# A change to a kernel

A Trainium2 kernel in raw Bass. Each change is traced through the code before it is run; then its result is given, and at the end why.

## The inputs

From the reference program:

~~~python
D_MODEL = 1024
BATCH = 1
SEQ = 128
DEPTH = 2
DEC_BATCH = 1
DEC_SEQ = 256
PAST_LEN = 128
GRID_W = 64
N_HEADS = 4
DK = D_MODEL // 8
DV = D_MODEL // 4
DK_TOT = N_HEADS * DK
DV_TOT = N_HEADS * DV
GATE_RANK = 16
GATE_TAU = 16.0
CHUNK = 64
N_GLA = (DEPTH + 1) // 2
N_MLSTM = DEPTH // 2
GLA_IN = 2 * DK_TOT + 2 * DV_TOT + 2 * GATE_RANK
MLSTM_IN = 2 * DK_TOT + 2 * DV_TOT + 4 * N_HEADS
N_GROUPS = 4
EXPERTS_PER_GROUP = 8
N_EXPERTS = N_GROUPS * EXPERTS_PER_GROUP
D_EXPERT = D_MODEL // 4
TOP_K_IN_GROUP = 2
DN_ALPHA = (2.0 * DEPTH) ** 0.25
DN_BETA = (8.0 * DEPTH) ** -0.25
LN_EPS = 1e-5
kernel_name = "hybrid_gla_mlstm_hmoe_diffusion_step"
F32 = jnp.float32
~~~

The reference program's inputs, by name, type and shape:

~~~text
x_prompt: float32 [1, 128, 1024]
x_sample: float32 [1, 256, 1024]
state_gla_S: float32 [1, 1, 2, 4, 128, 256]
state_mlstm_C: float32 [1, 1, 2, 4, 128, 256]
state_mlstm_n: float32 [1, 1, 2, 4, 128]
state_mlstm_m: float32 [1, 1, 2, 4]
c: float32 [1, 1024]
c_ctx: float32 [1024]
gla_w_in: float32 [1, 1024, 3104]
gla_w_gate: float32 [1, 2, 16, 512]
gla_b_gate: float32 [1, 2, 512]
gla_norm_g: float32 [1, 1024]
gla_w_out: float32 [1, 1024, 1024]
mlstm_w_in: float32 [1, 1024, 3088]
mlstm_b_gates: float32 [1, 4, 4]
mlstm_norm_g: float32 [1, 1024]
mlstm_w_out: float32 [1, 1024, 1024]
adaln_w: float32 [2, 1024, 6144]
adaln_b: float32 [2, 6144]
ln_g: float32 [2, 2, 1024]
ln_b: float32 [2, 2, 1024]
moe_w_group: float32 [2, 1024, 4]
moe_b_group: float32 [2, 4]
moe_w_expert: float32 [2, 1024, 32]
moe_b_expert: float32 [2, 32]
moe_w_gate: float32 [2, 32, 1024, 256]
moe_w_up: float32 [2, 32, 1024, 256]
moe_w_down: float32 [2, 32, 256, 1024]
~~~

## The kernel

This version passes the check below. Parts that the changes do not touch are left out, as marked.

~~~python
from contextlib import ExitStack
import numpy as np
import concourse.bass as bass
from concourse import mybir
F32 = mybir.dt.float32
BF16 = mybir.dt.bfloat16
I32 = mybir.dt.int32
ALU = mybir.AluOpType
ACT = mybir.ActivationFunctionType
AX = mybir.AxisListType.X
P = 128
D = 1024
KD = D // P
DEPTH = 2
N_CTX, N_LAT = 128, 256
N = N_CTX + N_LAT
NT = N // P
GRID_W = 64
H = 4
DK, DV = 128, 256
MV = DV // P
RANK = 16
TAU = 16.0
CH = 64
NCH = N // CH
NGRP, EPG = 4, 8
NE = NGRP * EPG
DE = 256
FE = DE // P
EPS = 1e-5
ALPHA = (2.0 * DEPTH) ** 0.25
CAP = 64
# ... lines 33 to 39 stand in the diff
CT = 4
# ... lines 41 to 53 stand in the diff
GROUP = {what: n for n, what in enumerate(ORDER)}
EXP_AT = [GROUP["exp", l, 0] for l in range(DEPTH)]
N_GROUPS = [EXP_AT[l] + NE for l in range(DEPTH)]
MOD_BANK = {(0, 0): 2, (0, 1): 3, (0, 2): 4, (1, 0): 2, (1, 1): 3, (1, 2): 6}
AFTER = ((0, 3), (1, 0), (1, 3))
OUT_W = (256, 128, 128)
OUT_CHUNKS = [(j, c) for j in range(3) for c in range(OUT_W[j] // P)]
# ... lines 61 to 73 left out
        for lat, d, s, n, more in chain_steps(dirs):
# ... lines 75 to 80 left out
def backbone_step(nc, A, O):
    ctx = ExitStack()
    with ctx:
        def sb(name, shape, dt=F32):
            return ctx.enter_context(nc.sbuf_tensor(name, shape, dt))
        def sem(name):
# ... lines 87 to 113 stand in the diff
        ones = sb("ones", [P, P])
        onesb = sb("onesb", [P, P], BF16)
        trib = sb("trib", [P, P], BF16)
        rowsel = sb("rowsel", [H, H, P])
        causal = sb("causal", [P, 2, NT, P])
        keep = sb("keep", [P, N])
        fresh = sb("fresh", [H, N])
        slot_f = sb("slot_f", [P, NS])
# ... lines 122 to 129 stand in the diff
        def part(stage, *dims):
            size = int(np.prod(dims))
            a = taken[stage]
            taken[stage] += size
            assert taken[stage] <= REGION, (stage, taken)
# ... lines 135 to 137 left out
            if len(dims) == 3:
                v = v.rearrange("p (a b c) -> p a b c", a=dims[0], b=dims[1])
            if len(dims) == 4:
                v = v.rearrange("p (a b c d) -> p a b c d", a=dims[0], b=dims[1], c=dims[2])
            return v
        oT = part("mix", KD, N)
# ... lines 144 to 151 stand in the diff
        rT = part("mix", 2, MV, N)
        ktok = part("mix", 2, NT, P)
        am = sb("am", [P, 2, N])
        st = part("mix", 4, 2, DV)
        wgate = st.rearrange("p a b c -> p (a b c)")[0:2 * RANK, 0:2 * H * DK].rearrange("p (a b) -> p a b", a=2)
# ... lines 157 to 168 left out
        rows = [part("mix", 2, N) for _ in range(7)]
# ... lines 170 to 189 left out
        sg = part("moe", DE)
        hid = part("moe", DE)
        hidT = part("moe", FE, G * CAP)
        xs = part("moe", KD, G * CAP)
        lgt = part("moe", NT, NGRP + NE)
        R = {n: sb("r_" + n, [P, NT]) for n in ("gmax", "gpm", "gsum", "gw", "m1", "m2", "pm", "dd", "den", "w1", "w2", "s1", "s2")}
# ... lines 196 to 202 left out
        mb = sb("mb", [P, NT, NE], BF16)
        cnt = sb("cnt", [P, NE])
        cums = sb("cums", [P, NE])
# ... lines 206 to 236 stand in the diff
                  [N_PJ_L0 + 1 + PJ_HEAD * (h + 1) + 6 * h for h in range(H)]]
        block = ctx.enter_context(nc.Block())
        @block.sync
        def _(sp):
            sp.dma_start(cT[:, :, :], A["cT"]).then_inc(S["c_in"], 16)
            def load(g, src, widths=(PIECE,) * 3):
                for j in range(3):
                    if g >= G:
                        sp.wait_ge(used[j], g - G + 1)
                    sp.dma_start(ring[:, g % G, j, 0:widths[j]], src(j)).then_inc(landed[g % G][j], 16)
# ... lines 247 to 255 stand in the diff
                    load(g, lambda j: A["w_in"][(l * H + n) * 3 + j])
                    continue
                if what == "out":
                    at = (0, OUT_W[0] * KD, (OUT_W[0] + OUT_W[1]) * KD)
                    load(g, lambda j: A["w_out"][l * G_OUT + n, :, at[j]:at[j] + OUT_W[j] * KD],
# ... lines 261 to 264 left out
                g0 = g
                if l == 0:
                    sp.wait_ge(S["heads_done"], 1)
                    sp.dma_start(st0[:, :, :], A["st_ml"]).then_inc(S["state_in"], 16)
                assert g0 % G == 0
                p0 = l * NE // G
# ... lines 271 to 273 left out
                def up_weights(i):
                    for u in range(G):
                        sp.wait_ge(used[0], G * i + (g0 + u - G + 1))
                        bring(i, u, 0)
                    if isinstance(i, int) and i == 0:
                        sp.wait_ge(used[1], g0)
                    else:
                        sp.wait_ge(S["gu_ready"], i + p0)
                    for u in range(G):
                        bring(i, u, 1)
                def down_weights(i):
                    for u in range(G):
                        if isinstance(i, int) and i == 0:
                            sp.wait_ge(used[2], g0 + u - G + 1)
                        else:
                            sp.wait_ge(S["dn_ready"], G * i + (l * NE + u - G + 1))
# ... lines 290 to 292 left out
                up_weights(1)
                with sp.Fori(2, NE // G) as i:
                    up_weights(i)
# ... lines 296 to 314 stand in the diff
            sp.wait_ge(S["y_out"], 16 * KD // 2)
        @block.gpsimd
        def _(pool):
            steps = [0]
            def own(ins):
                steps[0] += 1
                ins.then_inc(S["pool_step"], 1)
                pool.wait_ge(S["pool_step"], steps[0])
            ready = lambda ins: ins.then_inc(S["consts"], 1)
# ... lines 324 to 330 left out
            pool.dma_start(wgate[0:RANK, 0, :], A["wgate"][0]).then_inc(S["wgate_in"], 16)
            pool.dma_start(wgate[RANK:2 * RANK, 1, :], A["wgate"][1]).then_inc(S["wgate_in"], 16)
            own(pool.memset(ident[:, :], 0.0))
            ready(pool.affine_select(out=ident[:, :], in_=ident[:, :], compare_op=ALU.not_equal, fill=1.0,
                                     base=0, pattern=[[-1, P]], channel_multiplier=1))
            own(pool.memset(trib[:, :], 1.0))
            ready(pool.affine_select(out=trib[:, :], in_=trib[:, :], compare_op=ALU.is_gt, fill=0.0,
                                     base=0, pattern=[[1, P]], channel_multiplier=-1))
            own(pool.memset(rowsel[:, :, :], 0.0))
            ready(pool.affine_select(out=rowsel[:, :, :], in_=rowsel[:, :, :], compare_op=ALU.not_equal, fill=1.0,
                                     base=0, pattern=[[-1, H], [0, P]], channel_multiplier=1))
            own(pool.memset(causal[:, :, :, :], 1.0))
            own(pool.affine_select(out=causal[:, 0], in_=causal[:, 0], compare_op=ALU.is_ge, fill=0.0,
                                   base=0, pattern=[[0, NT], [1, P]], channel_multiplier=-1))
            own(pool.affine_select(out=causal[:, 1], in_=causal[:, 1], compare_op=ALU.is_ge, fill=0.0,
                                   base=0, pattern=[[0, NT], [-1, P]], channel_multiplier=1))
            ready(pool.affine_select(out=causal[:, 0, :, CH:P], in_=causal[:, 0, :, CH:P], compare_op=ALU.is_ge, fill=0.0,
                                     base=-CH, pattern=[[0, NT], [0, CH]], channel_multiplier=1))
            ready(pool.affine_select(out=causal[:, 1, :, 0:CH], in_=causal[:, 1, :, 0:CH], compare_op=ALU.is_ge, fill=0.0,
                                     base=CH - 1, pattern=[[0, NT], [0, CH]], channel_multiplier=-1))
# ... lines 351 to 356 left out
            for k in range(EPG):
                ins = pool.memset(ramp[:, k:k + 1], float(EPG - k))
            ready(ins)
            for j in range(MAXJ):
                ins = pool.memset(jcap[:, j, :], float(CAP * (j + 1)))
# ... lines 362 to 370 stand in the diff
                    pool.wait_ge(S["fin_state"], l * H + h + 1)
                    for d in range(2):
                        dst = (O["new_S"] if l == 0 else O["new_C"])[d, h]
                        pool.dma_start(dst, sfin[:, h % 2, d, :]).then_inc(out_state[h % 2], 16)
                if l == 0:
                    pool.wait_ge(S["z_ready"], 2 * KD)
                    own(pool.memset(wgt, 0.0))
                    for y in range(4):
                        pool.dma_start(wgt[:, :, 32 * y:32 * y + H], A["wgt"][y]).then_inc(S["wgt_in"], 16)
# ... lines 380 to 383 left out
            for b in range(2):
                pool.wait_ge(out_state[b], 16 * DEPTH * H)
        @block.tensor
        def _(pe):
# ... lines 388 to 395 left out
            def mm(out, lhsT, rhs, start, stop):
                ins = pe.matmul(out, lhsT, rhs, start=start, stop=stop, skip_group_check=True)
                if read_pieces and start and not stop:
                    ins.then_inc(used[read_pieces.pop()], 1)
# ... lines 400 to 404 left out
            def mod_piece(l, i):
                r, k = divmod(i, KD)
                w = piece(GROUP["mod", l, i // 3], i % 3).rearrange("p (c n) -> p c n", c=CT)
                b = bank[MOD_BANK[l, r]]
                for c in range(CT):
                    ins = pe.matmul(b[c * P // CT:(c + 1) * P // CT, :], scT[:, k, :], w[:, c, :],
                                    start=k == 0, stop=k == KD - 1, skip_group_check=True)
                    if c == 0 and read_pieces:
                        ins.then_inc(used[read_pieces.pop()], 1)
                ins.then_inc(used[i % 3], 1)
# ... lines 415 to 620 left out
            def out_projection(l, begun):
                pe.wait_ge(S["o_ready"], (l + 1) * H)
                for c in range(KD):
                    j, at = OUT_CHUNKS[c % len(OUT_CHUNKS)]
# ... lines 625 to 638 left out
            def route(l):
# ... lines 640 to 646 left out
                ins.then_inc(S["rt_ready"], 1)
# ... lines 648 to 653 left out
                pe.wait_ge(S["assign"], l + 1)
# ... lines 655 to 659 left out
                ins.then_inc(S["ranks"], 1)
            def gather(l):
                for q in range(2):
                    pe.wait_ge(S["slots"], 2 * l + q + 1)
                    for k in range(KD):
                        b = pj()
# ... lines 666 to 680 stand in the diff
                        if sig is not None and k == (j + 1) * KD // 2 - 1:
                            ins.then_inc(sig, 1)
                return ins
            def turn_hidden(sig):
                for f in range(FE):
                    ins = pe.transpose(bank[3][:, f * P:(f + 1) * P], hid[:, f * P:(f + 1) * P], ident[:, :])
                ins.then_inc(sig, 1)
            def down(u, sig):
                w = ring[:, u, 2, :].rearrange("p (f n) -> p f n", f=FE)
                for k in range(KD):
                    for f in range(FE):
                        ins = pe.matmul(bank[4 + u][:, k * CAP:(k + 1) * CAP], w[:, f, k * P:(k + 1) * P],
                                        hidT[:, f, u * CAP:(u + 1) * CAP], start=f == 0, stop=f == FE - 1, skip_group_check=True)
                ins.then_inc(sig, 1)
            def experts(l):
                g0 = EXP_AT[l]
                p0 = l * NE // G
                assert not read_pieces
                at = lambda i: i * 16 + 16 * (g0 // G + 1)
                def up_first(i):
                    pe.wait_ge(S["xs_ready"], i + (p0 + 1))
                    if not (isinstance(i, int) and p0 + i == 0):
                        pe.wait_ge(S["hid_ready"], i + p0)
                    for u in range(G):
                        pe.wait_ge(landed[u][0], at(i))
                    up_half(0, used[0])
                def up_second(i):
                    for u in range(G):
                        pe.wait_ge(landed[u][1], at(i))
                    up_half(1).then_inc(S["gu_ready"], 1)
                def turn_step(i):
                    pe.wait_ge(S["hid_ready"], i + (p0 + 1))
                    pe.sem_inc(used[1], G)
                    turn_hidden(S["ht_ready"])
                def down_step(i):
                    pe.wait_ge(S["ht_sb"], i + (p0 + 1))
                    if not (isinstance(i, int) and p0 + i == 0):
                        pe.wait_ge(S["ya_done"], i + p0)
                        pe.wait_ge(S["yd_done"], i + p0)
                    if not (isinstance(i, int) and i == 0):
                        pe.sem_inc(used[2], G)
                    for u in range(G):
                        pe.wait_ge(landed[u][2], at(i))
# ... lines 724 to 730 left out
                with pe.Fori(2, NE // G) as i:
                    up_first(i)
                    turn_step(i - 1)
# ... lines 734 to 758 stand in the diff
                    for q in range(2):
                        b = pj()
                        for k in range(4):
                            ins = pe.transpose(b[:, k * P:(k + 1) * P], yg[:, 4 * q + k, c * P:(c + 1) * P], ident[:, :])
# ... lines 763 to 784 left out
            for l in range(DEPTH):
                if l == 0:
                    for i in range(9):
                        mod_piece(0, i)
                    pe.wait_ge(S["consts"], N_CONST)
# ... lines 790 to 799 left out
                    pe.wait_ge(S["wgate_in"], 32)
# ... lines 801 to 805 left out
                else:
                    mod_turn(1, 2)
                    pe.wait_ge(S["wgt_in"], 64)
# ... lines 809 to 813 left out
                for n in range(PJ_HEAD):
                    project(l, 0, n)
                    if l == 0 and n in (2, 5):
                        mod_piece(0, 12 + n // 3)
                if l == 0:
# ... lines 819 to 826 stand in the diff
                        for d in range(2):
                            for t in range(NT):
                                i = (y * 2 + d) * NT + t
                                pe.transpose(bank[7][:, i * H:(i + 1) * H], r[0:H, d, t * P:(t + 1) * P], ident[0:H, 0:H])
# ... lines 831 to 833 left out
                    ins.then_inc(S["colps"], 1)
                    pe.wait_ge(S["colsb"], 1)
# ... lines 836 to 841 stand in the diff
                pe.sem_inc(S["heads_done"], 1)
                out_projection(l, begun)
# ... lines 844 to 850 left out
        def _(act):
# ... lines 852 to 854 left out
            f(scT[:, :, 0:2], cT[:, :, :], ACT.Silu).then_inc(S["silu_c"], 1)
# ... lines 856 to 859 left out
            def own(ins):
                steps[0] += 1
                ins.then_inc(S["act_step"], 1)
                act.wait_ge(S["act_step"], steps[0])
# ... lines 864 to 979 left out
            for l in range(DEPTH):
# ... lines 981 to 1033 left out
                act.wait_ge(S["gexp_in"], 2 * l + 1)
                f(gsc[:, :, :], gsc[:, :, :], ACT.Exp).then_inc(S["gexp"], 1)
                act.wait_ge(S["gexp_in"], 2 * l + 2)
                f(R["dd"][:, :], R["dd"][:, :], ACT.Exp).then_inc(S["gexp"], 1)
                act.wait_ge(S["slots"], 2 * l + 1)
# ... lines 1039 to 1042 left out
                act.sem_inc(S["xg_ready"], 1)
# ... lines 1044 to 1046 left out
                act.sem_inc(S["cw_ready"], 1)
                e0 = l * NE
                p0 = l * NE // G
                def gate(i):
                    act.wait_ge(S["gu_ready"], i + (p0 + 1))
                    f(sg, bank[2][:, 0:DE], ACT.Silu).then_inc(S["sg_ready"], 1)
                def keep_hidden(i):
                    act.wait_ge(S["ht_ready"], i + (p0 + 1))
                    f(hidT.rearrange("p a b -> p (a b)"), bank[3][:, 0:FE * P], ACT.Copy).then_inc(S["ht_sb"], 1)
                def place(off):
                    return f(yg[:, :, bass.ds(off, CAP)], bank[4][:, :].rearrange("p (k n) -> p k n", k=KD), ACT.Copy)
                def keep_y(i):
                    off = act.value_load(offi[0:1, bass.ds(i * G, 1)], min_val=0, max_val=NS)
                    act.wait_ge(S["dn_ready"], i * G + (e0 + 1))
                    if not (isinstance(i, int) and p0 + i == 0):
                        act.wait_ge(S["yd_done"], i + p0)
                    place(off).then_inc(S["ya_done"], 1)
                gate(0)
                with act.Fori(1, NE // G) as i:
                    keep_hidden(i - 1)
                    gate(i)
                    keep_y(i - 1)
# ... lines 1069 to 1086 stand in the diff
                act.wait_ge(S["pj_free"], n_pj[0])
                act.sem_inc(S["ysl_ready"], 1)
                scaled_by_gate(l, 2 * l + 1, 5)
                normalise(2 * l + 1)
        @block.vector
        def _(dve):
            steps = [0]
            def own(ins):
                steps[0] += 1
                ins.then_inc(S["dve_step"], 1)
                dve.wait_ge(S["dve_step"], steps[0])
            def behind(ins):
                steps[0] += 1
                return ins.then_inc(S["dve_step"], 1)
            def catch_up():
                dve.wait_ge(S["dve_step"], steps[0])
            def mod_rows(l, r):
                i = r * KD + KD - 1
                dve.wait_ge(used[i % 3], GROUP["mod", l, i // 3] + 1)
                dve.tensor_copy(modrow[:, :], bank[MOD_BANK[l, r]][:, :]).then_inc(S["mod_sb"], 1)
            def mod_columns(l, r):
# ... lines 1108 to 1116 left out
                dve.sem_inc(S["mod_ready"], 1)
# ... lines 1118 to 1220 left out
            for l in range(DEPTH):
# ... lines 1222 to 1244 left out
                else:
                    dve.wait_ge(S["pj_free"], N_PJ_L0 + 1)
                    own(dve.tensor_tensor(graw[0:H], graw[0:H], bgt[:, :].unsqueeze(2).broadcast_to([H, 4, N]), ALU.add))
                    dve.sem_inc(S["exp_in"], 1)
# ... lines 1249 to 1274 left out
                    dve.sem_inc(S["exp_in"], 1)
                    dve.wait_ge(S["colsb"], 1)
                def scale_gla(h, parts):
                    b = h % 2
                    dve.wait_ge(S["pj_free"], PJ_END[0][h] - PJ_HEAD + 2)
                    for part in parts:
                        for d in range(2):
                            for e, src in (((eb, kT), (ec, kT)), ((ea, qT), (ed, qT)))[part]:
                                ins = dve.tensor_tensor(e[:, d * H + h, :], e[:, d * H + h, :], src[:, b, :], ALU.mult)
                    if 1 in parts:
                        ins.then_inc(S["scaled"], 1)
                if l == 0:
# ... lines 1287 to 1293 stand in the diff
                        v = ed[:, d * H:(d + 1) * H, :].rearrange("p a (n c) -> p a n c", c=CH)
                        behind(dve.tensor_copy(dec[:, d * H:(d + 1) * H, :], v[:, :, :, last]))
                    catch_up()
                    scale_gla(0, (1,))
                for h in range(H):
                    b = h % 2
                    if l == 0:
# ... lines 1301 to 1312 left out
                                scale_gla(h + 1, (0,))
                        states(l, h, (0, 1), n_ds, between)
                        dve.sem_inc(S["fin_state"], 1)
# ... lines 1316 to 1321 stand in the diff
                        for d in range(2):
                            base = PJ_END[1][h] + 3 * d
                            dve.wait_ge(S["pj_free"], base + 1)
# ... lines 1325 to 1330 left out
                            dve.wait_ge(S["pj_free"], base + 2)
                            dve.tensor_tensor(qe[:, d, :], qT[:, b, :], einb[:, d, :], ALU.mult).then_inc(S["am_ready"], 1)
                        if h >= 1:
                            head_norm(l, h - 1)
                        for d in range(2):
# ... lines 1336 to 1346 left out
                            dve.sem_inc(S["den_free"], 1)
# ... lines 1348 to 1351 left out
                            if d == 1:
                                own(dve.tensor_tensor(num[:, :, :], num[:, :, :], nsq[:, :, :], ALU.add))
                                dve.sem_inc(S["num_sb"], 1)
                        dve.sem_inc(S["fin_state"], 1)
                head_norm(l, H - 1)
                head_scale(l, H - 1)
                if l == 1:
                    dve.sem_inc(S["fin_m"], 1)
# ... lines 1360 to 1375 left out
                dve.sem_inc(S["gexp_in"], 1)
# ... lines 1377 to 1385 left out
                dve.sem_inc(S["gexp_in"], 1)
# ... lines 1387 to 1392 left out
                dve.tensor_tensor(mb[:, :, :], o12[:, 0], o12[:, 1], ALU.add).then_inc(S["assign"], 1)
                dve.wait_ge(S["gexp"], 2 * l + 2)
# ... lines 1395 to 1400 left out
                dve.wait_ge(S["ranks"], l + 1)
# ... lines 1402 to 1410 left out
                for q in range(2):
# ... lines 1412 to 1415 left out
                    for t in range(NT):
                        behind(dve.scalar_tensor_tensor(out=sel[:, t, c], in0=slot_f[:, c], scalar=R["s2"][:, t:t + 1],
                                                        in1=sel[:, t, c], op0=ALU.is_equal, op1=ALU.add))
                    catch_up()
# ... lines 1420 to 1451 stand in the diff
                p0 = l * NE // G
                def take(off, u):
                    return dve.tensor_copy(xs[:, :, u * CAP:(u + 1) * CAP], xg[:, :, bass.ds(off, CAP)])
                def bring_x(i):
                    off = [dve.value_load(offi[0:1, bass.ds(i * G + u, 1)], min_val=0, max_val=NS) for u in range(G)]
                    if not (isinstance(i, int) and p0 + i == 0):
                        dve.wait_ge(S["gu_ready"], i + p0)
# ... lines 1459 to 1461 left out
                def hidden():
                    return dve.tensor_tensor(hid, sg, bank[2][:, DE:2 * DE], ALU.mult)
                def keep_hidden(i):
                    dve.wait_ge(S["sg_ready"], i + (p0 + 1))
                    hidden().then_inc(S["hid_ready"], 1)
                def place(off):
                    return dve.tensor_copy(yg[:, :, bass.ds(off, CAP)], bank[5][:, :].rearrange("p (k n) -> p k n", k=KD))
                def keep_y(i):
                    off = dve.value_load(offi[0:1, bass.ds(i * G + 1, 1)], min_val=0, max_val=NS)
                    dve.wait_ge(S["dn_ready"], i * G + (e0 + 2))
                    dve.wait_ge(S["ya_done"], i + (p0 + 1))
                    place(off).then_inc(S["yd_done"], 1)
                dve.wait_ge(S["xg_ready"], l + 1)
# ... lines 1475 to 1478 left out
                    bring_x(i)
                    keep_hidden(i - 1)
                    keep_y(i - 2)
# ... lines 1482 to 1499 stand in the diff
                    def mod_next(k):
                        if k == 4:
                            mod_rows(1, 1)
# ... lines 1503 to 1509 left out
def kernel(x_prompt, x_sample, state_gla_S, state_mlstm_C, state_mlstm_n, state_mlstm_m, c, c_ctx,
# ... lines 1511 to 1516 left out
    def feat(a):
        a = np.asarray(a)
        a = a.reshape(a.shape[:-1] + (a.shape[-1] // P, P))
        return np.moveaxis(a, -1, 0)
    def rows(a, cols):
        a = np.asarray(a)[:, cols]
        return a.reshape(-1, P, a.shape[1]).transpose(1, 0, 2).reshape(P, -1)
    def tokens(a):
        return np.asarray(a).reshape(-1, KD, P).transpose(2, 1, 0)
    r_ = np.r_
# ... lines 1527 to 1535 left out
    go = ro + H * DV
# ... lines 1537 to 1541 left out
    w_moe = np.stack([
        up[:, :, 0:D // 2].reshape(DEPTH, NE, KD // 2, P, 2 * DE).transpose(0, 1, 3, 2, 4).reshape(DEPTH, NE, P, PIECE),
        up[:, :, D // 2:D].reshape(DEPTH, NE, KD // 2, P, 2 * DE).transpose(0, 1, 3, 2, 4).reshape(DEPTH, NE, P, PIECE),
        np.asarray(moe_w_down).reshape(DEPTH, NE, FE, P, D).transpose(0, 1, 3, 2, 4).reshape(DEPTH, NE, P, PIECE)], 2)
    nf = D // 4
    freqs = np.exp(-np.log(10000.0) * np.arange(nf) / nf).astype(np.float32)
# ... lines 1548 to 1573 stand in the diff
    nc = bacc.Bacc("TRN2", target_bir_lowering=False, num_devices=1, dynamic_dma_scratch_size=4096)
    ins = {n: np.ascontiguousarray(a) for n, a in ins.items()}
    A = {n: nc.dram_tensor("in_" + n, a.shape, mybir.dt.from_np(a.dtype), kind="ExternalInput").ap() for n, a in ins.items()}
# ... lines 1577 to 1582 left out
~~~

## The check

Each version is built for the chip and then run in the instruction-level simulator with its race detector on. The run must end, and the outputs must be finite and agree with the reference within bounds. A version can fail by a data race, a semaphore race, a deadlock, NaN or inf, wrong values, a read of memory that it has not written, or a refusal by the build. The simulator fills memory that was never written with NaN and refuses most reads of bytes that still belong to an earlier tile.

## Change 1, to the kernel above

~~~diff
--- before.py
+++ after.py
@@ -33,7 +33,7 @@
 NS = 2 * N
 NSP = NS + CAP
 MAXJ = N // CAP - 1
-MAXL = (NS - 1) // CAP // 2 * 2 + 2
+MAXL = (NS - 1) // CAP
 SC = NS // P
 G = 2
 PIECE = 2048
@@ -41,13 +41,16 @@
 MODN = PIECE // CT
 MROUNDS = 6 * D // PIECE
 BIG = 3.0e38
+SMALL_W = DEPTH * 6 * KD + 4 * DEPTH * KD + 2 * KD + KD // 2 * (N_LAT // GRID_W + GRID_W) + KD * 2 * RANK + 2 * H + DEPTH * KD * (NGRP + NE) + 2 * H
+TINY_W = 2 + 4 + DEPTH * (NGRP + NE)
 STREAMS = ((0, 0, N_CTX), (1, N_CTX, N))
 G_MOD, G_HEAD, G_OUT, G_EXP = MROUNDS * KD // 3, H, 2, NE
 ORDER = []
 for _l in range(DEPTH):
     if _l == 0:
         ORDER += [("mod", 0, i) for i in range(4)] + [("in", 0, 0)]
-        ORDER += [("mod", 0, i) for i in range(4, G_MOD)] + [("in", 0, h) for h in range(1, H)]
+        ORDER += [("mod", 0, i) for i in range(4, 6)] + [("in", 0, 1)]
+        ORDER += [("mod", 0, i) for i in range(6, G_MOD)] + [("in", 0, h) for h in range(2, H)]
     else:
         ORDER += [("mod", 1, i) for i in range(G_MOD)] + [("in", 1, h) for h in range(H)]
     ORDER += [("out", _l, q) for q in range(G_OUT)] + [("exp", _l, e) for e in range(NE)]
@@ -87,27 +90,42 @@
             return ctx.enter_context(nc.semaphore(name))
         bank = [ctx.enter_context(nc.psum_tensor(f"bank{i}", [P, 512], F32)) for i in range(8)]
         ring = sb("ring", [P, G, 3, PIECE])
+        small = sb("small", [P, SMALL_W])
+        tiny = sb("tiny", [H, TINY_W])
+        small_at, tiny_at = [0], [0]
+        def packed(tile, at, parts, *dims):
+            size = int(np.prod(dims))
+            v = tile[0:parts, at[0]:at[0] + size]
+            at[0] += size
+            if len(dims) == 2:
+                v = v.rearrange("p (a b) -> p a b", a=dims[0])
+            if len(dims) == 3:
+                v = v.rearrange("p (a b c) -> p a b c", a=dims[0], b=dims[1])
+            return v
+        modb = packed(small, small_at, P, DEPTH, 6 * KD)
+        lng = packed(small, small_at, P, 2 * DEPTH, KD)
+        lnb = packed(small, small_at, P, 2 * DEPTH, KD)
+        hng = packed(small, small_at, P, 2, KD)
+        posr = packed(small, small_at, P, KD // 2, N_LAT // GRID_W)
+        posc = packed(small, small_at, P, KD // 2, GRID_W)
+        wglr = packed(small, small_at, P, KD, 2 * RANK)
+        bgate = packed(small, small_at, P, 2 * H)
+        wrt = packed(small, small_at, P, DEPTH, KD, NGRP + NE)
+        n0 = packed(small, small_at, P, 2 * H)
+        m0 = packed(tiny, tiny_at, H, 2)
+        bgt = packed(tiny, tiny_at, H, 4)
+        brt = packed(tiny, tiny_at, 1, DEPTH, NGRP + NE)
+        assert small_at[0] == SMALL_W and tiny_at[0] == TINY_W
         xT = sb("xT", [P, KD, N])
         hT = sb("hT", [P, KD, N])
         modrow = sb("modrow", [P, MODN])
         zT = sb("zT", [P, KD, N])
         st0 = sb("st0", [P, 2 * H, DV])
-        n0 = sb("n0", [P, 2 * H])
-        m0 = sb("m0", [H, 2])
         cT = sb("cT", [P, KD, 2])
         scT = sb("scT", [P, KD, P // CT])
         mod = sb("mod", [P, DEPTH, 6 * KD, 2])
-        modb = sb("modb", [P, DEPTH, 6 * KD])
         cg = sb("cg", [P, KD, 2])
         cb = sb("cb", [P, KD, 2])
-        lng = sb("lng", [P, 2 * DEPTH, KD])
-        lnb = sb("lnb", [P, 2 * DEPTH, KD])
-        hng = sb("hng", [P, 2, KD])
-        wglr = sb("wglr", [P, KD, 2 * RANK])
-        bgate = sb("bgate", [P, 2 * H])
-        bgt = sb("bgt", [H, 4])
-        wrt = sb("wrt", [P, DEPTH, KD, NGRP + NE])
-        brt = sb("brt", [1, DEPTH, NGRP + NE])
         ident = sb("ident", [P, P])
         ones_d = sb("ones_d", [P, P])
         ones_v = sb("ones_v", [P, P])
@@ -122,8 +140,10 @@
         ramp = sb("ramp", [P, EPG])
         epst = sb("epst", [P, 1])
         onet = sb("onet", [P, 1])
-        jcap = sb("jcap", [1, MAXJ, NE])
-        eidx = sb("eidx", [1, MAXJ, NE])
+        jcap = sb("jcap", [MAXL, MAXJ, NE])
+        eidx = sb("eidx", [MAXL, MAXJ, NE])
+        rank_i = sb("rank_i", [MAXL, 1], I32)
+        rank_f = sb("rank_f", [MAXL, 1])
         REGION = 22656
         region = sb("region", [P, REGION])
         taken = {"mix": 0, "moe": 0}
@@ -144,8 +164,6 @@
         wgt = oT[:, :, 0:P]
         early = oT.rearrange("p a b -> p (a b)")
         slot_i = early[:, 0:NS].bitcast(I32)
-        posc = early[:, NS:NS + KD // 2 * GRID_W].rearrange("p (a b) -> p a b", b=GRID_W)
-        posr = early[:, NS + KD // 2 * GRID_W:NS + KD // 2 * (GRID_W + N_LAT // GRID_W)].rearrange("p (a b) -> p a b", a=KD // 2)
         qT = part("mix", 2, N)
         kT = part("mix", 2, N)
         vt = part("mix", 2, NT, DV)
@@ -206,31 +224,28 @@
         offs = sb("offs", [P, NE])
         slt = part("moe", NT, NE)
         offi = sb("offi", [1, NE], I32)
-        xrow = [hT[0:1, 2 + i, 0:MAXJ * NE].rearrange("p (a b) -> p a b", a=MAXJ) for i in range(4)]
-        xone = hT[0:1, 6, 0:MAXJ * NE]
+        xrow = [hT[0:MAXL, 2 + i, 0:MAXJ * NE].rearrange("p (a b) -> p a b", a=MAXJ) for i in range(5)]
+        xone = hT[0:MAXL, 7, 0:MAXJ * NE]
+        xcol = sb("xcol", [MAXL, 2])
         xlist = sb("xlist", [1, 2 * MAXL + 1])
         xlisti = sb("xlisti", [1, 2 * MAXL + 1], I32)
-        evens = sb("evens", [1, MAXL // 2])
         S = {n: sem(n) for n in (
             "small_in", "c_in", "x_in", "state_in", "consts", "sc_zero", "silu_c", "mod_sb", "mod_cols", "z_norm", "y_ready", "mod_ready", "h_ready",
             "pj_ready", "pj_free", "gates_in", "logit_sb", "gate_sp", "gate_d", "e_ready",
             "scaled", "kt_ready", "kt_sb", "sc_ready", "am_ready", "num_ready", "num_sb", "ds_ready",
             "state_ready", "mean_ready", "cent", "sq_ready", "var_ready", "std_ready", "o_ready", "den_free", "num_cp",
             "fin_state", "yscaled", "z_ready", "lmean", "lcent", "lsq", "lvar", "lstd",
-            "rt_ready", "rt_done", "gexp_in", "gexp", "assign", "ranks", "slots", "lists", "pw_ready", "xg_ready",
+            "rt_ready", "rt_done", "list_col", "list_row", "gexp_in", "gexp", "assign", "ranks", "slots", "lists", "pw_ready", "xg_ready",
             "cw_ready", "xs_ready", "gu_ready", "sg_ready", "hid_ready", "ht_ready", "ht_sb", "dn_ready", "ya_done", "yd_done", "ysl_ready",
             "rows_ready", "rows_sb", "exp_in", "exp_out", "colps", "colsb", "y_out", "m_out", "fin_m",
-            "dve_step", "act_step", "pool_step", "heads_done", "wgt_in", "wgate_in", "ring_back")}
+            "dve_step", "act_step", "pool_step", "heads_done", "wgt_in", "wgate_in")}
         out_state = [sem(f"out_state{b}") for b in range(2)]
         used = [sem(f"used{j}") for j in range(3)]
         landed = [[sem(f"landed{u}_{j}") for j in range(3)] for u in range(G)]
-        X = [{n: sem(f"x{n}{l}") for n in ("land", "xs", "gu", "sg", "hid", "ht", "hts", "dn", "ya", "yd")} for l in range(DEPTH)]
-        SMALL = [(modb[:, :, :], A["modb"]), (lng[:, :, :], A["lng"]), (lnb[:, :, :], A["lnb"]),
-                 (hng[:, :, :], A["hng"]), (posr[:, :, :], A["posr"]), (posc[:, :, :], A["posc"]),
-                 (wglr[:, :, :], A["wglr"]), (bgate[:, :], A["bgate"]), (wrt[:, :, :, :], A["wrt"]), (brt[:, :, :], A["brt"]),
-                 (n0[:, :], A["n0"]), (m0[:, :], A["m0"]), (bgt[:, :], A["bgt"])]
+        X = [{n: sem(f"x{n}{l}") for n in ("land", "xs", "u0", "gu", "sg", "hid", "ht", "hts", "dn", "ya")} for l in range(DEPTH)]
+        SMALL = [(small[:, :], A["small"]), (tiny[:, :], A["tiny"])]
         N_SMALL = 16 * len(SMALL)
-        N_CONST = 18
+        N_CONST = 19
         PJ_HEAD = 2 + NT + MV
         N_PJ_L0 = 1 + 2 * H + H * PJ_HEAD + KD + 2 * NT + 2 * KD + SC + 2 * SC + KD
         PJ_END = [[1 + 2 * H + PJ_HEAD * (h + 1) for h in range(H)],
@@ -247,9 +262,9 @@
             for g, (what, l, n) in enumerate(ORDER):
                 if what == "mod":
                     load(g, lambda j: A["w_mod"][(l * G_MOD + n) * 3 + j])
-                    if l == 0 and n == 2:
+                    if l == 0 and n == 1:
                         sp.dma_start(xT[:, :, :], A["xT"]).then_inc(S["x_in"], 16)
-                    if l == 0 and n == G_MOD - 1:
+                    if l == 0 and n == 5:
                         sp.dma_start(st0[:, :, :], A["st_gla"]).then_inc(S["state_in"], 16)
                     continue
                 if what == "in":
@@ -296,19 +311,16 @@
                     down_weights(i - 1)
                 down_weights(NE // G - 1)
                 sp.wait_ge(S["lists"], l + 1)
-                n_ext = sp.value_load(xlisti[0:1, 2 * MAXL:2 * MAXL + 1], min_val=0, max_val=MAXL // 2)
+                n_ext = sp.value_load(xlisti[0:1, 2 * MAXL:2 * MAXL + 1], min_val=0, max_val=MAXL)
                 with sp.If(n_ext > 0):
-                    sp.wait_ge(S["gu_ready"], p0 + NE // G)
-                    sp.wait_ge(S["dn_ready"], (l + 1) * NE)
                     with sp.Fori(0, n_ext) as i:
-                        for u in range(G):
-                            e = sp.value_load(xlisti[0:1, bass.ds(i * G + u, 1)], min_val=0, max_val=NE - 1)
-                            for j in range(3):
-                                sp.dma_start(ring[:, u, j, :],
-                                             A["w_moe"][bass.ds((e + l * NE) * 3 + j, 1)].rearrange("a p n -> p (a n)"))\
-                                  .then_inc(X[l]["land"], 16)
-                        sp.wait_ge(X[l]["dn"], i * G + G)
-                        sp.sem_inc(S["ring_back"], 1)
+                        e = sp.value_load(xlisti[0:1, bass.ds(i, 1)], min_val=0, max_val=NE - 1)
+                        for j, freed in enumerate(("u0", "gu", "dn")):
+                            sp.wait_ge(X[l][freed], i + 1)
+                            sp.dma_start(ring[:, 0, j, :],
+                                         A["w_moe"][bass.ds((e + l * NE) * 3 + j, 1)].rearrange("a p n -> p (a n)"))\
+                              .then_inc(X[l]["land"], 16)
+                    sp.wait_ge(X[l]["dn"], n_ext + 1)
             for k in range(0, KD, 2):
                 sp.wait_ge(S["y_ready"], k + 2)
                 sp.dma_start(O["y"][:, k:k + 2], xT[:, k:k + 2, :]).then_inc(S["y_out"], 16)
@@ -362,9 +374,9 @@
             ready(ins)
             for e in range(NE):
                 ins = pool.memset(eidx[:, :, e:e + 1], float(e))
-            for q in range(MAXL // 2):
-                ins = pool.memset(evens[:, q:q + 1], float(2 * q))
             ready(ins)
+            own(pool.iota(rank_i[:, :], pattern=[[0, 1]], base=1, channel_multiplier=1))
+            ready(pool.tensor_copy(rank_f[:, :], rank_i[:, :]))
             ready(pool.memset(am[:, :, :], 0.0))
             for l in range(DEPTH):
                 for h in range(H):
@@ -666,15 +678,20 @@
                         for t in range(NT):
                             ins = mm(b[:, 0:N], htok[:, t, k * P:(k + 1) * P], sel[:, t, q * N:(q + 1) * N], t == 0, t == NT - 1)
                         ins.then_inc(S["pj_ready"], 1)
+                pe.wait_ge(S["list_col"], l + 1)
+                for y in range(2):
+                    ins = pe.matmul(bank[6][0:1, y * MAXL:(y + 1) * MAXL], xcol[:, y:y + 1], ident[0:MAXL, 0:MAXL],
+                                    start=True, stop=True, skip_group_check=True)
+                ins.then_inc(S["list_row"], 1)
                 pe.wait_ge(S["pw_ready"], l + 1)
                 for c in range(SC):
                     b = pj()
                     for t in range(NT):
                         ins = pe.transpose(b[:, t * P:(t + 1) * P], pw[:, t, c * P:(c + 1) * P], ident[:, :])
                     ins.then_inc(S["pj_ready"], 1)
-            def up_half(j, sig=None):
+            def up_half(j, sig=None, pair=range(G)):
                 for k in range(j * KD // 2, (j + 1) * KD // 2):
-                    for u in range(G):
+                    for u in pair:
                         at = (k - j * KD // 2) * 2 * DE
                         ins = pe.matmul(bank[2][u * CAP:(u + 1) * CAP, :], xs[:, k, u * CAP:(u + 1) * CAP],
                                         ring[:, u, j, at:at + 2 * DE], start=k == 0, stop=k == KD - 1, skip_group_check=True)
@@ -734,25 +751,29 @@
                     up_second(i)
                     down_step(i - 1)
                 turn_step(NE // G - 1)
+                pe.sem_inc(X[l]["u0"], 1)
+                pe.sem_inc(X[l]["gu"], 1)
                 down_step(NE // G - 1)
                 pe.wait_ge(S["ya_done"], p0 + NE // G)
-                pe.wait_ge(S["yd_done"], p0 + NE // G)
-                pe.sem_inc(used[2], G)
+                pe.sem_inc(X[l]["dn"], 1)
                 pe.wait_ge(S["lists"], l + 1)
-                n_ext = pe.value_load(xlisti[0:1, 2 * MAXL:2 * MAXL + 1], min_val=0, max_val=MAXL // 2)
+                n_ext = pe.value_load(xlisti[0:1, 2 * MAXL:2 * MAXL + 1], min_val=0, max_val=MAXL)
                 with pe.If(n_ext > 0):
                     with pe.Fori(0, n_ext) as i:
                         pe.wait_ge(X[l]["xs"], i + 1)
-                        pe.wait_ge(X[l]["land"], i * 96 + 96)
-                        up_half(0)
-                        up_half(1).then_inc(X[l]["gu"], 1)
+                        pe.wait_ge(X[l]["land"], i * 48 + 32)
+                        up_half(0, X[l]["u0"], (0,))
+                        up_half(1, X[l]["gu"], (0,))
                         pe.wait_ge(X[l]["hid"], i + 1)
-                        turn_hidden(X[l]["ht"])
+                        for f in range(FE):
+                            ins = pe.transpose(bank[3][:, f * CAP:(f + 1) * CAP], hid[0:CAP, f * P:(f + 1) * P], ident[0:CAP, 0:CAP])
+                        ins.then_inc(X[l]["ht"], 1)
                         pe.wait_ge(X[l]["hts"], i + 1)
-                        for u in range(G):
-                            down(u, X[l]["dn"])
+                        pe.wait_ge(X[l]["land"], i * 48 + 48)
                         pe.wait_ge(X[l]["ya"], i + 1)
-                        pe.wait_ge(X[l]["yd"], i + 1)
+                        down(0, X[l]["dn"])
+                pe.wait_ge(S["yd_done"], p0 + NE // G)
+                pe.sem_inc(used[2], G)
             def combine(l):
                 pe.wait_ge(S["cw_ready"], l + 1)
                 for c in range(SC):
@@ -819,8 +840,6 @@
                     for i in range(14, 18):
                         mod_piece(0, i)
                     mod_turn(0, 1)
-                    for i in range(18, 24):
-                        mod_piece(0, i)
                 if l == 1:
                     pe.wait_ge(S["rows_ready"], 1)
                     for y, r in enumerate((urow, ulr)):
@@ -836,6 +855,8 @@
                 for h in range(H):
                     (attend_gla if l == 0 else attend_mlstm)(h)
                     if l == 0 and h == 0:
+                        for i in range(18, 24):
+                            mod_piece(0, i)
                         mod_turn(0, 2)
                 begun = finish_heads(l)
                 pe.wait_ge(S["num_ready"], H if l == 0 else 3 * H)
@@ -1069,18 +1090,18 @@
                 keep_hidden(NE // G - 1)
                 keep_y(NE // G - 1)
                 act.wait_ge(S["lists"], l + 1)
-                n_ext = act.value_load(xlisti[0:1, 2 * MAXL:2 * MAXL + 1], min_val=0, max_val=MAXL // 2)
+                n_ext = act.value_load(xlisti[0:1, 2 * MAXL:2 * MAXL + 1], min_val=0, max_val=MAXL)
+                act.wait_ge(S["yd_done"], p0 + NE // G)
+                act.sem_inc(X[l]["ya"], 1)
                 with act.If(n_ext > 0):
-                    act.wait_ge(S["yd_done"], p0 + NE // G)
                     with act.Fori(0, n_ext) as i:
-                        off = act.value_load(xlisti[0:1, bass.ds(i * G + MAXL, 1)], min_val=0, max_val=NS)
-                        act.wait_ge(X[l]["gu"], i + 1)
-                        f(sg, bank[2][:, 0:DE], ACT.Silu).then_inc(X[l]["sg"], 1)
+                        off = act.value_load(xlisti[0:1, bass.ds(i + MAXL, 1)], min_val=0, max_val=NS)
+                        act.wait_ge(X[l]["gu"], i + 2)
+                        f(sg[0:CAP], bank[2][0:CAP, 0:DE], ACT.Silu).then_inc(X[l]["sg"], 1)
                         act.wait_ge(X[l]["ht"], i + 1)
-                        f(hidT.rearrange("p a b -> p (a b)"), bank[3][:, 0:FE * P], ACT.Copy).then_inc(X[l]["hts"], 1)
-                        act.wait_ge(X[l]["dn"], i * G + 1)
+                        f(hidT[:, :, 0:CAP], bank[3][:, 0:FE * CAP].rearrange("p (a b) -> p a b", a=FE), ACT.Copy).then_inc(X[l]["hts"], 1)
+                        act.wait_ge(X[l]["dn"], i + 2)
                         place(off).then_inc(X[l]["ya"], 1)
-                        act.wait_ge(X[l]["yd"], i + 1)
                 for c in range(SC):
                     for q in range(2):
                         free(f(ysl[:, c, q * 512:(q + 1) * 512], pj()[:, :], ACT.Copy))
@@ -1287,7 +1308,6 @@
                     dve.wait_ge(S["e_ready"], 2)
                     scale_gla(0, (0,))
                     mod_columns(0, 1)
-                    mod_rows(0, 2)
                     dve.wait_ge(S["e_ready"], 4)
                     for d in range(2):
                         last = CH - 1 if d == 0 else 0
@@ -1316,6 +1336,7 @@
                         if h + 1 < H:
                             scale_gla(h + 1, (1,))
                         if h == 0:
+                            mod_rows(0, 2)
                             mod_columns(0, 2)
                     else:
                         dve.wait_ge(S["sc_ready"], 2 * H + h + 1)
@@ -1420,32 +1441,30 @@
                     if q == 1:
                         own(dve.memset(xg[:, :, NS:NSP], 0.0))
                     dve.sem_inc(S["slots"], 1)
+                ob = lambda a: a[0:MAXL, :].unsqueeze(1).broadcast_to([MAXL, MAXJ, NE])
+                more, pos, start, key, pick = xrow
+                own(dve.tensor_tensor(more, ob(cnt), jcap[:, :, :], ALU.is_gt))
+                flat = lambda a: a.rearrange("p a b -> p (a b)")
+                own(dve.memset(xone, 1.0))
+                own(dve.tensor_tensor_scan(flat(pos), xone, flat(more), 0.0, ALU.mult, ALU.add))
+                own(dve.tensor_tensor(key, pos, more, ALU.mult))
+                own(dve.tensor_copy(xlist[:, 2 * MAXL:2 * MAXL + 1], flat(pos)[0:1, MAXJ * NE - 1:MAXJ * NE]))
+                own(dve.tensor_tensor(start, ob(offs), jcap[:, :, :], ALU.add))
+                own(dve.tensor_scalar(xone[:, 0:NE], cums[0:MAXL, :], float(-CAP), None, ALU.add))
+                own(dve.tensor_tensor(start, start, ob(xone[:, 0:NE]), ALU.min))
+                own(dve.tensor_scalar(start, start, float(-NS), None, ALU.add))
+                for y, what in enumerate((eidx[:, :, :], start)):
+                    own(dve.scalar_tensor_tensor(out=pick, in0=key, scalar=rank_f[:, 0:1], in1=what, op0=ALU.is_equal, op1=ALU.mult))
+                    own(dve.tensor_reduce(xcol[:, y:y + 1], flat(pick), AX, ALU.add))
+                dve.sem_inc(S["list_col"], 1)
                 for t in range(NT):
                     own(dve.tensor_scalar(pw[:, t, :], slot_f[:, :], R["s1"][:, t:t + 1], R["w1"][:, t:t + 1], ALU.is_equal, ALU.mult))
                     own(dve.tensor_scalar(htw, slot_f[:, :], R["s2"][:, t:t + 1], R["w2"][:, t:t + 1], ALU.is_equal, ALU.mult))
                     own(dve.tensor_tensor(pw[:, t, :], pw[:, t, :], htw, ALU.add))
                 dve.sem_inc(S["pw_ready"], 1)
-                ob = lambda a: a[0:1, :].unsqueeze(1).broadcast_to([1, MAXJ, NE])
-                more, pos, start, key = xrow
-                own(dve.tensor_tensor(more, ob(cnt), jcap[:, :, :], ALU.is_gt))
-                flat = lambda a: a.rearrange("p a b -> p (a b)")
-                behind(dve.memset(xone, 1.0))
-                catch_up()
-                own(dve.tensor_tensor_scan(flat(pos), xone, flat(more), 0.0, ALU.mult, ALU.add))
-                count = flat(start)[:, 0:MAXL // 2]
-                own(dve.tensor_tensor(count, flat(pos)[:, MAXJ * NE - 1:MAXJ * NE].broadcast_to([1, MAXL // 2]), evens[:, :], ALU.is_gt))
-                own(dve.tensor_reduce(xlist[:, 2 * MAXL:2 * MAXL + 1], count, AX, ALU.add))
-                own(dve.tensor_tensor(key, pos, more, ALU.mult))
-                own(dve.tensor_tensor(start, ob(offs), jcap[:, :, :], ALU.add))
-                own(dve.tensor_scalar(xone[:, 0:NE], cums[0:1, :], float(-CAP), None, ALU.add))
-                own(dve.tensor_tensor(start, start, ob(xone[:, 0:NE]), ALU.min))
-                own(dve.tensor_scalar(start, start, float(-NS), None, ALU.add))
-                for i in range(MAXL):
-                    own(dve.scalar_tensor_tensor(out=pos, in0=key, scalar=float(i + 1), in1=eidx[:, :, :], op0=ALU.is_equal, op1=ALU.mult))
-                    own(dve.tensor_reduce(xlist[:, i:i + 1], flat(pos), AX, ALU.add))
-                    own(dve.scalar_tensor_tensor(out=pos, in0=key, scalar=float(i + 1), in1=start, op0=ALU.is_equal, op1=ALU.mult))
-                    own(dve.tensor_reduce(xlist[:, MAXL + i:MAXL + i + 1], flat(pos), AX, ALU.add))
-                own(dve.tensor_scalar(xlist[:, MAXL:2 * MAXL], xlist[:, MAXL:2 * MAXL], float(NS), None, ALU.add))
+                dve.wait_ge(S["list_row"], l + 1)
+                behind(dve.tensor_copy(xlist[:, 0:MAXL], bank[6][0:1, 0:MAXL]))
+                own(dve.tensor_scalar(xlist[:, MAXL:2 * MAXL], bank[6][0:1, MAXL:2 * MAXL], float(NS), None, ALU.add))
                 own(dve.tensor_copy(xlisti[:, :], xlist[:, :]))
                 dve.sem_inc(S["lists"], 1)
                 e0 = l * NE
@@ -1482,18 +1501,14 @@
                 keep_hidden(NE // G - 1)
                 keep_y(NE // G - 2)
                 keep_y(NE // G - 1)
-                n_ext = dve.value_load(xlisti[0:1, 2 * MAXL:2 * MAXL + 1], min_val=0, max_val=MAXL // 2)
+                n_ext = dve.value_load(xlisti[0:1, 2 * MAXL:2 * MAXL + 1], min_val=0, max_val=MAXL)
                 with dve.If(n_ext > 0):
                     with dve.Fori(0, n_ext) as i:
-                        off = [dve.value_load(xlisti[0:1, bass.ds(i * G + (MAXL + u), 1)], min_val=0, max_val=NS) for u in range(G)]
-                        for u in range(G):
-                            ins = take(off[u], u)
-                        ins.then_inc(X[l]["xs"], 1)
+                        off = dve.value_load(xlisti[0:1, bass.ds(i + MAXL, 1)], min_val=0, max_val=NS)
+                        dve.wait_ge(X[l]["gu"], i + 1)
+                        take(off, 0).then_inc(X[l]["xs"], 1)
                         dve.wait_ge(X[l]["sg"], i + 1)
-                        hidden().then_inc(X[l]["hid"], 1)
-                        dve.wait_ge(X[l]["dn"], i * G + G)
-                        dve.wait_ge(X[l]["ya"], i + 1)
-                        place(off[1]).then_inc(X[l]["yd"], 1)
+                        dve.tensor_tensor(hid[0:CAP], sg[0:CAP], bank[2][0:CAP, DE:2 * DE], ALU.mult).then_inc(X[l]["hid"], 1)
                 if l == 0:
                     mod_rows(1, 0)
                     mod_columns(1, 0)
@@ -1548,26 +1563,25 @@
     def emb(n):
         a = np.arange(n, dtype=np.float32)[:, None] * freqs
         return np.concatenate([np.sin(a), np.cos(a)], -1).reshape(n, KD // 2, P).transpose(2, 1, 0)
+    small = [feat(adaln_b), feat(np.asarray(ln_g).reshape(2 * DEPTH, D)), feat(np.asarray(ln_b).reshape(2 * DEPTH, D)),
+             feat(np.stack([np.asarray(gla_norm_g[0]), np.asarray(mlstm_norm_g[0])])), emb(N_LAT // GRID_W), emb(GRID_W),
+             rows(gla_w_in[0], r_[go:go + 2 * RANK]), feat(np.asarray(gla_b_gate[0]).reshape(-1)),
+             np.concatenate([np.asarray(moe_w_group), np.asarray(moe_w_expert)], 2)
+               .reshape(DEPTH, KD, P, NGRP + NE).transpose(2, 0, 1, 3),
+             np.asarray(state_mlstm_n[0, 0]).reshape(2 * H, DK).T]
+    small = np.concatenate([a.reshape(P, -1) for a in small], 1)
+    tiny = np.zeros((H, TINY_W), np.float32)
+    tiny[:, 0:2] = np.asarray(state_mlstm_m[0, 0]).T
+    tiny[:, 2:6] = np.asarray(mlstm_b_gates[0]).T
+    tiny[0, 6:] = np.concatenate([np.asarray(moe_b_group), np.asarray(moe_b_expert)], 1).reshape(-1)
     ins = {
         "xT": np.concatenate([tokens(x_prompt[0]), tokens(x_sample[0])], 2),
         "cT": tokens(np.stack([np.asarray(c_ctx), np.asarray(c[0])])),
-        "modb": feat(adaln_b),
-        "lng": feat(np.asarray(ln_g).reshape(2 * DEPTH, D)),
-        "lnb": feat(np.asarray(ln_b).reshape(2 * DEPTH, D)),
-        "hng": feat(np.stack([np.asarray(gla_norm_g[0]), np.asarray(mlstm_norm_g[0])])),
-        "posr": emb(N_LAT // GRID_W), "posc": emb(GRID_W),
-        "wglr": rows(gla_w_in[0], r_[go:go + 2 * RANK]).reshape(P, KD, 2 * RANK),
         "wgate": np.asarray(gla_w_gate[0]),
-        "bgate": feat(np.asarray(gla_b_gate[0]).reshape(-1)),
         "wgt": np.stack([rows(mlstm_w_in[0], r_[go + H * y:go + H * (y + 1)]).reshape(P, KD, H) for y in range(4)]),
-        "bgt": np.asarray(mlstm_b_gates[0]).T,
-        "wrt": np.concatenate([np.asarray(moe_w_group), np.asarray(moe_w_expert)], 2)
-                 .reshape(DEPTH, KD, P, NGRP + NE).transpose(2, 0, 1, 3),
-        "brt": np.concatenate([np.asarray(moe_b_group), np.asarray(moe_b_expert)], 1)[None],
         "st_gla": np.asarray(state_gla_S[0, 0]).reshape(2 * H, DK, DV).transpose(1, 0, 2),
         "st_ml": np.asarray(state_mlstm_C[0, 0]).reshape(2 * H, DK, DV).transpose(1, 0, 2),
-        "n0": np.asarray(state_mlstm_n[0, 0]).reshape(2 * H, DK).T,
-        "m0": np.asarray(state_mlstm_m[0, 0]).T,
+        "small": small, "tiny": tiny,
         "w_mod": w_mod, "w_in": np.stack(w_in), "w_out": np.stack(w_out), "w_moe": w_moe.reshape(DEPTH * NE * 3, P, PIECE),
     }
     outs = {"y": (P, KD, N), "new_S": (2, H, DK, DV), "new_C": (2, H, DK, DV), "new_n": (DK, 2 * H), "new_m": (H, 2)}
~~~

### Trace

1. The hunks, in order.
 - MAXL 12 -> 11; SMALL_W and TINY_W added; ORDER moves `("in",0,1)` ahead of mod groups 6 and 7.
 - Small tensors become views of `small` and `tiny`; posr and posc leave `early`.
 - jcap and eidx grow to MAXL partitions; rank_i, rank_f and xcol are new; xrow has five rows.
 - Semaphores: list_col, list_row and X "u0" added; ring_back and X "yd" removed; N_CONST 19.
 - sync: xT and st0 loads move; extra experts go one at a time into ring[:,0,j].
 - pool: iota and copy. PE: list transposes into bank 6, single extras, pieces 18 to 23 after head 0.
 - ACT and DVE: single-expert extras; DVE moves mod_rows(0,2) and rebuilds the list. Host: packing.

2. Counts. NS = 768 and CAP = 64, so MAXL = 767//64 = 11. Extras total the sum of floor((cnt-1)/64), at most 11. ORDER for l=0 holds 4+1+2+1+2+2+2 = 14 groups ahead of its experts, so `assert g0 % G == 0` stays true. The count of `ready` calls rises by one (the tensor_copy of rank_f) and the evens memsets carried no increment of their own: 18 -> 19 agrees.

3. Packing. The host concatenates modb, lng, lnb, hng, posr, posc, wglr, bgate, wrt, n0, the same order as the `packed` calls. tiny has 2+4+72 columns, with columns 0:2, 2:6 and 6: filled as m0, bgt, brt. N_SMALL becomes 32 from two DMAs. All bytes of both are written.

4. List. `key` holds the 1-based position of an extra, and rank_f = partition + 1, so partition r selects extra r. cnt, cums and offs have 128 partitions. xone is set by `own(memset)` before the scan; it is overwritten with cums only afterwards. The matmul of xcol (11 rows, 1 column) with a 11x11 identity gives [1,11] at columns 0:11 and 11:22 of bank 6. DVE waits list_row before it reads. The start value has NS subtracted and is restored by `float(NS)`; an unselected row gives 0-0+768 = 768, within max_val. The wait chain is list_col -> list_row -> lists, with pw_ready signalled before DVE waits: no cycle.

5. Head 0. Row 2 accumulates in bank 4: pieces 16 and 17 before attention, 18 to 23 after `attend_gla(0)`. Does attention of head 0 write bank 4, and does it project head 1 before mod group 6? The body of attend_gla is left out. DVE copies the row at the end of h == 0, before PE's mod_turn(0,2) can use it. The printed lines decide neither question.

6. Handoff into the extras. `pe.sem_inc(X[l]["u0"], 1)` and "gu" follow turn_step(15), which waited hid_ready for the last pair; both up halves had finished by then. "dn" is raised after ya_done of the last pair, which followed the u=0 down. Slots ring[:,0,0..2] and bank 4's data are therefore finished with. ya gets its first count after yd_done, so the first down may write bank 4. No cycle: the increments exist before any extra waits on them.

7. Steady trips of compute. DVE waits gu >= i+1, so xs is rewritten after up(i-1). ACT waits gu >= i+2, which is up(i). PE waits hid(i), then ht, hts, ya >= i+1 (the place of i-1), then down. sg, hid, bank 2 and bank 3 each have a reader's wait before the next write. Operands are [0:64] partitions, and hidT[:, :, 0:CAP] matches bank 3's two blocks of 64 columns.

8. The weight semaphore. sync does, for j = 0,1,2, `sp.wait_ge(X[l][freed], i + 1)` and a DMA with `.then_inc(X[l]["land"], 16)`. PE does `pe.wait_ge(X[l]["land"], i * 48 + 32)` before up_half(0) and up_half(1), and 48 only before down. Is the third DMA held back until the 32 has been seen? Trip 0: u0, gu and dn are all 1 from step 6, without PE having passed the land wait. So all three DMAs can be in flight, totalling 48. The wait for 32 needs j=0 and j=1 complete. But 16 from j=2 plus 16 from j=0, or partial counts of all three, also make 32.

9. Does one queue order them? The Trainium skill's page on DMA states that completion is not FIFO per issuing engine, and that two DMAs in flight sharing a semaphore can let a wait pass before the earlier data has landed. Same-queue issue therefore gives these loads' increments no order. Trip 1: j=0 waits u0 >= 2 and j=1 waits gu >= 2, both early; j=2 waits dn >= 2, given by down(0). Nothing makes dn wait for the new j=0 and j=1 to land, so j=2 may fly beside them; PE's wait for 80 is met from 48 by any 32 of 48. The last trip is the same. The removed code waited 96 per trip for all six, which no subset could meet. The suspicion stands wherever n_ext > 0.

10. The tail. The old PE loop waited X ya and yd at i+1 after down. Now the wait `X[l]["ya"] >= i+1` covers only the previous place. After the loop PE waits only yd_done and goes to combine, whose transposes read yg. The first transposes wait on cw_ready and a pj bank, while ACT's last `place(off)` follows dn >= i+2. No printed wait orders the first yg reads (columns 0:128) after that place; later columns come behind ACT's own pj copies. It is a conflict if the last extra starts below column 128, which depends on data.

11. Does n_ext exceed 0? An average expert holds 24 of 64 slots, and the router inputs are not shown. Tokens share position and conditioning terms, so an expert above 64 is plausible but not certain.

12. Weighing. Packing, list and compute waits close. Step 5 stays open on unseen lines. The land wait in steps 8 and 9 is met on the first extra, before the place/transposes question of step 10, and does not depend on which slot is used. The forecast is a semaphore race: a wait for 32 that the third DMA's increments can help meet. A data race on yg or on the ring is the next candidate; a pass requires no extras or a checker that orders one queue's completions.

Verdict before the run: it fails with a semaphore race (chance of passing: 30 in 100).

### Result

The version failed with a semaphore race.

~~~text
SemaphoreRace: PE (I-2019) waits for semaphore $194 xland0 >= 32, which can be met by SP (I-270) (incremented it to 16), SP (I-278) (incremented it to 32) and also by SP (I-278) (incremented it to 32), SP (I-286) (incremented it to 48): on hardware the wait may pass after either.
~~~

## Trying a fix

Steps 8 and 9 found it: `xland0 >= 32` is met by SP I-270 plus I-278, yet I-286, the `j = 2` load, shares the count. That load needs its own semaphore. Step 10's dropped wait for the last `place(off)` is restored too.

~~~diff
--- before.py
+++ after.py
@@ -243,5 +243,5 @@
         used = [sem(f"used{j}") for j in range(3)]
         landed = [[sem(f"landed{u}_{j}") for j in range(3)] for u in range(G)]
-        X = [{n: sem(f"x{n}{l}") for n in ("land", "xs", "u0", "gu", "sg", "hid", "ht", "hts", "dn", "ya")} for l in range(DEPTH)]
+        X = [{n: sem(f"x{n}{l}") for n in ("land", "dland", "xs", "u0", "gu", "sg", "hid", "ht", "hts", "dn", "ya")} for l in range(DEPTH)]
         SMALL = [(small[:, :], A["small"]), (tiny[:, :], A["tiny"])]
         N_SMALL = 16 * len(SMALL)
@@ -320,5 +320,5 @@
                             sp.dma_start(ring[:, 0, j, :],
                                          A["w_moe"][bass.ds((e + l * NE) * 3 + j, 1)].rearrange("a p n -> p (a n)"))\
-                              .then_inc(X[l]["land"], 16)
+                              .then_inc(X[l]["dland" if j == 2 else "land"], 16)
                     sp.wait_ge(X[l]["dn"], n_ext + 1)
             for k in range(0, KD, 2):
@@ -762,5 +762,5 @@
                     with pe.Fori(0, n_ext) as i:
                         pe.wait_ge(X[l]["xs"], i + 1)
-                        pe.wait_ge(X[l]["land"], i * 48 + 32)
+                        pe.wait_ge(X[l]["land"], i * 32 + 32)
                         up_half(0, X[l]["u0"], (0,))
                         up_half(1, X[l]["gu"], (0,))
@@ -770,7 +770,8 @@
                         ins.then_inc(X[l]["ht"], 1)
                         pe.wait_ge(X[l]["hts"], i + 1)
-                        pe.wait_ge(X[l]["land"], i * 48 + 48)
+                        pe.wait_ge(X[l]["dland"], i * 16 + 16)
                         pe.wait_ge(X[l]["ya"], i + 1)
                         down(0, X[l]["dn"])
+                    pe.wait_ge(X[l]["ya"], n_ext + 1)
                 pe.wait_ge(S["yd_done"], p0 + NE // G)
                 pe.sem_inc(used[2], G)
~~~

`land` now gains exactly 32 per trip, and the next `j = 0` load waits for `u0`, raised after PE's wait. `dland` gains 16, and the next `j = 2` load waits for `dn`. The final `ya` count is n_ext + 1, raised by ACT without needing PE's later work, so no cycle arises. Two more semaphores are likely to fit. The left-out lines around bank 4, bank 6 and head 0 remain the main risk. Chance of passing: 80 in 100.

The patched version passed the check.

The run confirms a cure for the shared count, though the patched version was not run on a chip. `dland` keeps the third load out of PE's wait for the first two. The added wait `X[l]["ya"] >= n_ext + 1` puts PE's yg reads behind the last `place(off)`. No message named it, so its need is not proven.

## Why change 1 failed

A wait on a shared count proves a given set of loads only if every other increment of that semaphore that it does not count is ordered after the wait or after the increments that it counts. The `j = 2` load was ordered after neither, which is what the message reports. Before the change, the wait for 96 needed all six loads, and the next six stood behind the `dn` wait. A chip could read `ring[:, 0, 0, :]` or `ring[:, 0, 1, :]` stale; that was not run there.

The trace in hindsight. The forecast was right, and steps 8 and 9 decided it.

Step 2 is false where it says "the evens memsets carried no increment of their own": the `ready(ins)` after that loop sat on the last evens memset, and now falls on the last `eidx` memset. Its total of 19 holds, through `ready(pool.tensor_copy(...))`. Step 7 lists `ht` among PE's waits, but PE raises it and ACT waits for it; the order it draws from this holds.

The result settles step 11: the reported wait stands inside PE's loop over extras, so layer 0 has an extra. Step 5 rested on left-out lines. Step 10's open order is closed in the patched version by PE's wait on the last `ya`.

To carry over. When a change splits one wait for a group of DMAs into a wait for some of them on the same semaphore, check that each remaining increment is ordered after that wait or after the increments that it counts; if it is ordered after neither, it can stand in for one that is needed.
